# A change to a kernel

A Trainium2 kernel in raw Bass. Each change is traced through the code before it is run; then its result is given, and at the end why.

## The inputs

From the reference program:

~~~python
D_MODEL = 1024
BATCH = 1
SEQ = 256
DEPTH = 2
NSA_HEADS = 8
NSA_KV_GROUPS = 2
NSA_HPG = NSA_HEADS // NSA_KV_GROUPS
NSA_HEAD_DIM = 64
NSA_WIDTH = NSA_HEADS * NSA_HEAD_DIM
NSA_KV_WIDTH = NSA_KV_GROUPS * NSA_HEAD_DIM
NSA_N_KV = 6
CMP_BLOCK = 32
CMP_STRIDE = 16
SEL_BLOCK = 64
SEL_TOP_N = 16
WINDOW = 512
NSA_QBLOCK = 64
POOL_WINDOWS = (2, 4, 8, 16)
POOL_GROUPS = len(POOL_WINDOWS)
POOL_WIDTH = D_MODEL - NSA_WIDTH
POOL_GROUP_DIM = POOL_WIDTH // POOL_GROUPS
A_IN = NSA_WIDTH + NSA_N_KV * NSA_KV_WIDTH + 3 * NSA_HEADS + POOL_WIDTH
GLA_HEADS = 4
GLA_KEY_WIDTH = D_MODEL // 2
GLA_VAL_WIDTH = D_MODEL
GLA_DK = GLA_KEY_WIDTH // GLA_HEADS
GLA_DV = GLA_VAL_WIDTH // GLA_HEADS
GLA_GATE_RANK = 16
GLA_TAU = 16.0
GLA_CHUNK = 64
C_IN = 2 * GLA_KEY_WIDTH + 2 * GLA_VAL_WIDTH + GLA_GATE_RANK
D_FF = 4 * D_MODEL
N_EVEN = (DEPTH + 1) // 2
N_ODD = DEPTH // 2
ALPHA = (2 * DEPTH) ** 0.25
BETA = (8 * DEPTH) ** -0.25
LN_EPS = 1e-5
MASK_VALUE = -1e30
DEPTH_2 = 1
def setup_inputs(seed=0):
    out = dict(first_inputs(seed))
    for name, value in second_inputs(seed + 1).items():
        if name != "x":
            out[name + "_2"] = value
    return out
def setup_inputs(seed=0):
    import zlib
    import numpy as np
    out = dict(_drawn_inputs(seed))
    spreads = {}
    factors = {'a_cmp_pos': 8.0,
     'a_cmp_b1': 21.903,
     'c_gate_b': 5.487,
     'dn_norm_g_2': 2.846,
     'sgu_ln_g_2': 6.026,
     'sgu_ln_b_2': 37.303,
     'spatial_b_2': 2.9,
     'router_group_b_2': 6.204,
     'router_expert_b_2': 32.968,
     'ln2_b_2': 2.858}
    for name, (base, spread) in spreads.items():
        noise = np.random.default_rng([zlib.crc32(name.encode()), seed]).standard_normal(out[name].shape)
        drawn = base * np.exp(spread * noise) if base else spread * noise
        out[name] = __import__('jax').numpy.asarray(drawn.astype(out[name].dtype))
    for name, factor in factors.items():
        out[name] = (out[name] * factor).astype(out[name].dtype)
    return out
~~~

## The kernel

This version passes the check below. Parts that the changes do not touch are left out, as marked.

~~~python
from contextlib import ExitStack
import concourse.bass as bass
from concourse import mybir
ALU = mybir.AluOpType
ACT = mybir.ActivationFunctionType
AX = mybir.AxisListType
F32 = mybir.dt.float32
BF16 = mybir.dt.bfloat16
F32R = mybir.dt.float32r
P = 128
T = 256
TT = T // P
D = 1024
KT = D // P
BANK = 512
PIECE = 2048
W = 256
RING = 3
PARTS = 3
# ... lines 20 to 26 left out
NFF = 16
NEXP = 16
# ... lines 29 to 34 stand in the diff
LEVELS = 7
def build(nc, A, out):
    def bc(ap, shape):
        return ap.broadcast_to(shape)
    with ExitStack() as ctx:
        def sb(name, shape, dt=F32):
            return ctx.enter_context(nc.sbuf_tensor(name, shape, dt))
        sems = {}
        def S(name):
            if name not in sems:
                sems[name] = ctx.enter_context(nc.semaphore(name))
            return sems[name]
        PS = ctx.enter_context(nc.psum_tensor("PS", [P, 8, BANK], F32))
        ring = sb("ring", [P, RING, PIECE])
        w_hi = sb("w_hi", [P, PARTS, PIECE], F32R)
        w_lo = sb("w_lo", [P, PARTS, PIECE], F32R)
        xt = sb("xt", [P, TT, D])
        x_both = sb("x_both", [P, 2, KT, T], F32R)
        x_hi, x_lo = x_both[:, 0], x_both[:, 1]
# ... lines 54 to 57 left out
        ident = sb("ident", [P, P])
# ... lines 59 to 76 left out
        def narrow_view(t, name):
            o, n = NARROW[name]
# ... lines 79 to 85 stand in the diff
        in_group = sb("in_group", [P, TT, GROUPS], BF16)
        first = sb("first", [P, 1], mybir.dt.int32)
# ... lines 88 to 100 left out
        expert = sb("expert", [P, 13584], F32R)
# ... lines 102 to 180 left out
        s_y = carve(0, 8, T)
        u_u, u_v = carve(DB, TT, D), carve(13324, TT, D)
# ... lines 183 to 191 stand in the diff
        e_PT = expert[:, 12288:13568].rearrange("p (s n) -> p s n", s=SLOT_TILES)
        e_cl = expert[:, 13568:13584].rearrange("p (t a e) -> p t a e", t=TT, a=2)
        e_sg, e_h = carve(13584, 2, T), carve(14096, 2, T)
        e_lg = carve(14608, TT, 20)
        e_sm = carve(14656, 16, TT, 4)
        e_el = carve(14784, TT, 16)
        e_c = carve(14816, SLOT_TILES, PER_GROUP)
        e_of = carve(14836, 4, GROUPS)
        r_hi, r_lo = ((expert[:, 6144 + i * D:6144 + (i + 1) * D], o[:, KT // 2:].rearrange("p k n -> p (k n)")) for i, o in enumerate((o_hi, o_lo)))
        e_hi, e_lo = (t[:, 0:TT] for t in (o_hi, o_lo))
        def by_k(ap):
            return ap.rearrange("p (k q) -> p k q", k=KT)
        chunks = []
        def cols(pre, src, c0, n, first=0):
# ... lines 206 to 208 left out
        def paired(pre, src, c0, n, first=0):
# ... lines 210 to 212 left out
        def rowsof(pre, src, r0, n, first=0):
# ... lines 214 to 248 left out
        for hb in range(2):
# ... lines 250 to 254 left out
            else:
                paired("gs", wi, UV + 3072, 4)
                paired("uv", wi, UV + 1024 + 2 * W, 2, 6)
        paired("uv", wi, UV, 4)
# ... lines 259 to 285 stand in the diff
        split = [name for name, _ in chunks if name != "cmp_w1"]
        part = {name: m for m, name in enumerate(split)}
        first_expert = [name[0] for name, _ in chunks].index("gu")
        slots = [n % RING for n in range(first_expert)]
# ... lines 290 to 292 left out
        before = []
        for n, slot in enumerate(slots):
            before.append(held.get(slot))
            held[slot] = n
        def ring_at(n):
# ... lines 298 to 304 stand in the diff
            return t[:, n, :].rearrange("p (k n) -> p k n", k=KT)
        def rowview(t, n):
            return t[:, n, :].rearrange("p (k n) -> p k n", k=2)
        def arrived(eng, name):
            s, v = landed[name]
            eng.wait_ge(S(f"weights{s}"), v)
        use, used = {}, [0] * 8
# ... lines 312 to 315 left out
        def claim(pe, name, bank):
            n = used[bank]
            used[bank] += 1
            use[name] = bank, n
            if n:
                pe.wait_ge(S(f"evac{bank}"), n)
            return PS[:, bank, :]
        def close(ins, name, chunk=None):
            bank, n = use[name]
            ins.then_inc(S(f"full{bank}"), 1)
            pieces_for[name] = reached[0]
            filled_by[name] = len(filled)
            if chunk is not None:
                release[chunk] = f"full{bank}", n + 1
        def full(eng, name):
            bank, n = use[name]
            eng.wait_ge(S(f"full{bank}"), n + 1)
            return PS[:, bank, :]
        def evacuated(ins, name):
            ins.then_inc(S(f"evac{use[name][0]}"), 1)
        def read_out(eng, name):
            bank, n = use[name]
            eng.wait_ge(S(f"evac{bank}"), n + 1)
# ... lines 339 to 344 left out
        def _(pe):
            passed = [0]
            mm = nc.tensor.matmul
            def flat(ap):
                return ap.rearrange("p a b -> p (a b)")
            def spent(ins, chunk):
                passed[0] += 1
                ins.then_inc(S("w_spent"), 1)
                release[chunk] = "w_spent", passed[0]
            def take(chunk):
                m = part[chunk]
                reached[0] = m + 1
                pe.wait_ge(S("pieces_split"), m + 1)
                return m % PARTS
            def take_high(chunk):
                m = part[chunk]
                reached[0] = m + 1
                pe.wait_ge(S("hi_split"), m + 1)
                return m % PARTS
            def take_low(chunk):
                pe.wait_ge(S("pieces_split"), part[chunk] + 1)
            def high_products(out, w, x, token, first):
                for i in range(2):
                    a, b = (x[i], w) if token else (w, x[i])
                    mm(out, a, b, start=first and i == 0, stop=False, skip_group_check=True)
            def low_product(out, w, x, token, last):
                a, b = (x[0], w) if token else (w, x[0])
                return mm(out, a, b, start=False, stop=last, skip_group_check=True)
# ... lines 373 to 493 left out
                def rounded(t, b):
                    if (t, b) == (0, 1):
                        pe.wait_ge(S("x_hi"), l + 1)
                    else:
                        pe.wait_ge(S("x_hi_direct"), 3 * l + 2 * t + b + (t == 0))
# ... lines 499 to 581 left out
            def advance(steps, n=None):
                for i, _ in enumerate(steps):
                    if i + 1 == n:
                        return
# ... lines 586 to 724 left out
            def gathered(out, r, k, slots, first):
                for t in range(TT):
# ... lines 727 to 824 stand in the diff
                        claim(pe, ("m5", t, half), out_bank(t, half))
                    out = PS[:, out_bank(t, half), :]
                    for s in tiles:
                        read_out(pe, ("y", s, half))
                        for i, y in enumerate(e_y[s]):
# ... lines 830 to 836 stand in the diff
            for j in range(4):
# ... lines 838 to 1266 left out
            def kept_busy(n):
                for _ in range(n):
                    mm(PS[:, 5, :].rearrange("p (a b) -> p a b", a=4), identb[:], maskb[:].unsqueeze(1).broadcast_to([P, 4, P]), start=True, stop=True)
# ... lines 1270 to 1273 left out
            router_logits(1)
            kept_busy(1)
# ... lines 1276 to 1324 stand in the diff
                advance(gate_up(e, 0))
# ... lines 1326 to 1334 stand in the diff
                    last_down(t, half)
                    spread(t, (SLOT_TILES - 1,), last=True, halves=(half,))
# ... lines 1337 to 1339 left out
        def _(ve):
            v = nc.vector
            steps = [0]
            def after(ins):
                steps[0] += 1
                ins.then_inc(S("vec_step"), 1)
                ve.wait_ge(S("vec_step"), steps[0])
            pieces = [0]
            def split_ahead(n, ahead=PARTS - 1):
                while pieces[0] < min(n + ahead, len(split)):
                    m = pieces[0]
                    pieces[0] += 1
                    ve.wait_ge(S("hi_split"), m + 1)
                    v.tensor_tensor(w_lo[:, m % PARTS], ring_at(index[split[m]]), w_hi[:, m % PARTS].bitcast(F32), ALU.subtract)\
                        .then_inc(S("pieces_split"), 1)
            def bank(name, ahead=PARTS - 1):
                split_ahead(pieces_for[name], ahead)
                return full(ve, name)
# ... lines 1358 to 1360 left out
            def flat(ap):
                return ap.rearrange("p a b -> p (a b)")
# ... lines 1363 to 1443 left out
            v.memset(cst[:, 0:1], LN_EPS)
            v.memset(cst[:, 1:2], NORM_EPS)
# ... lines 1446 to 1454 stand in the diff
                v.memset(a_kk[64 * g:64 * g + 64, 1 - g], 0.0)
                v.memset(a_kc[64 * g:64 * g + 64, 1 - g], 0.0)
# ... lines 1457 to 1459 left out
            halves = [slice(h * PIECE // 2, (h + 1) * PIECE // 2) for h in range(2)]
            ve.wait_ge(S("first_weights"), 16)
            v.tensor_copy(w_hi[:, 0, halves[0]], ring[:, 0, halves[0]]).then_inc(S("first_hi"), 1)
            for h in range(2):
# ... lines 1464 to 1467 left out
                ve.wait_ge(S("hi_split" if h else "first_hi"), 1)
# ... lines 1469 to 1636 left out
                evacuated(v.tensor_copy(flat(c_S[:, 2 * j:2 * j + 2]), ps), ("gu", j))
# ... lines 1638 to 1880 left out
            def sm(i, n=4):
                return e_sm[:, i, :, 0:n]
# ... lines 1883 to 1894 left out
            grp = e_el.rearrange("p t (g j) -> p t g j", g=4)
# ... lines 1896 to 1927 stand in the diff
            v.tensor_tensor(sm(11), sm(11), one(12), ALU.mult)
            after(v.reciprocal(sm(14, 1), sm(14, 1)))
            after(v.tensor_tensor(sm(8), sm(8), sm(11), ALU.add))
# ... lines 1931 to 1979 stand in the diff
            a = nc.scalar.activation
            steps = [0]
            def after(ins):
                steps[0] += 1
                ins.then_inc(S("act_step"), 1)
                act.wait_ge(S("act_step"), steps[0])
            pieces = [0]
            def split_ahead(n, ahead=PARTS - 1):
                while pieces[0] < min(n + ahead, len(split)):
# ... lines 1989 to 1991 left out
                    if m >= PARTS:
                        sem, value = release[split[m - PARTS]]
                        act.wait_ge(S(sem), value)
                    a(w_hi[:, m % PARTS], ring_at(index[split[m]]), ACT.Copy).then_inc(S("hi_split"), 1)
            def bank(name, ahead=PARTS - 1):
                split_ahead(pieces_for[name], ahead)
                return full(act, name)
# ... lines 1999 to 2004 left out
            def flat(ap):
                return ap.rearrange("p a b -> p (a b)")
# ... lines 2007 to 2328 left out
            for j in range(4):
                ps = bank(("gT", j))
                a(flat(x_hi[:, 2 * j:2 * j + 2]), ps, ACT.Copy).then_inc(S("gated_hi"), 1)
            for j in range(4):
                ps = bank(("yT", j)).rearrange("p (k t) -> p k t", k=4)
                a(o_hi[:, 4 * (j // 2):4 * (j // 2) + 4, j % 2 * P:(j % 2 + 1) * P], ps, ACT.Copy).then_inc(S("y_hi"), 1)
# ... lines 2335 to 2337 left out
            def rounded_r(t):
                act.wait_ge(S("xt_ready"), 4 * TT + t + 1)
                a(r_hi[t], xt[:, t], ACT.Copy).then_inc(S("r_hi"), 1)
# ... lines 2341 to 2345 left out
            turned_half(0, 0)
# ... lines 2347 to 2352 stand in the diff
            n_norm[0] += 1
# ... lines 2354 to 2411 stand in the diff
            gp = nc.gpsimd
            steps = [0]
            def after(ins):
                steps[0] += 1
                ins.then_inc(S("pool_step"), 1)
                pool.wait_ge(S("pool_step"), steps[0])
# ... lines 2418 to 2420 left out
            def load_affine(n, rows=gb):
                for i in range(2):
                    gp.dma_start(rows[:, i, :], AFF[n][i].unsqueeze(0).broadcast_to([P, D])).then_inc(S("affine"), 16)
# ... lines 2424 to 2430 left out
            gp.tensor_copy(identb[:], ident[:]).then_inc(S("identity"), 1)
# ... lines 2432 to 2496 left out
            gp.dma_start(gw2[16:17, :], A["c_gate_b"]).then_inc(S("gate_w"), 16)
# ... lines 2498 to 2514 left out
            gp.dma_start(u_w, A["spatial_w_2"][0].rearrange("g t s -> t g s")).then_inc(S("sp_w"), 16)
            pool.wait_ge(S("sp_w"), 16)
            gp.affine_select(out=u_w, in_=u_w, compare_op=ALU.is_ge, fill=0.0, base=0, pattern=[[0, 8], [-1, P]],
                             channel_multiplier=1).then_inc(S("sp_w_masked"), 1)
# ... lines 2519 to 2525 stand in the diff
            for t in range(TT):
                sp.dma_start(xt[:, t], A["x"][0, t * P:(t + 1) * P, :]).then_inc(S(f"x_in{t}"), 16)
            def load_vectors():
                sp.wait_ge(S("rows_zero"), 1)
                loads = []
                def load(dst, src):
                    loads.append(sp.dma_start(dst, src).then_inc(S("vectors"), 16))
# ... lines 2533 to 2545 left out
            def load_small():
                def load(dst, src, done="small"):
                    sp.dma_start(dst, src).then_inc(S(done), 16)
# ... lines 2549 to 2558 left out
                load(brt[:, 4:20], A["router_expert_b_2"].broadcast_to([P, 16]))
# ... lines 2560 to 2567 stand in the diff
                else:
# ... lines 2569 to 2582 stand in the diff
                        sp.wait_ge(S(f"full{cmp_used[0]}"), cmp_used[1] + 1)
                if n == 0:
                    (_, src, _), = parts
                    for h, name in enumerate(("first_weights", "weights0")):
                        dst = ring[:, 0, h * PIECE // 2:(h + 1) * PIECE // 2].rearrange("p (k n) -> p k n", n=W)
# ... lines 2588 to 2594 stand in the diff
                        load_expert(what, e, k0, kn, ring_at(n), first_group)
                    continue
                for where, src, (k, c) in parts:
# ... lines 2598 to 2602 left out
                    sp.dma_start(dst, src).then_inc(S(f"weights{slots[n]}"), 16)
# ... lines 2604 to 2629 left out
~~~

## The check

Each version is built for the chip and then run in the instruction-level simulator with its race detector on. The run must end, and the outputs must be finite and agree with the reference within bounds. A version can fail by a data race, a semaphore race, a deadlock, NaN or inf, wrong values, a read of memory that it has not written, or a refusal by the build. The simulator fills memory that was never written with NaN and refuses most reads of bytes that still belong to an earlier tile.

## Change 1, to the kernel above

~~~diff
--- before.py
+++ after.py
@@ -29,6 +29,7 @@
 GROUPS = 4
 PER_GROUP = NEXP // GROUPS
 SLOT_TILES = GROUPS + 1
+STEPS = SLOT_TILES * PER_GROUP
 VECTORS = 16 * 14
 SMALL = 16 * 8
 FIRST_SMALL = 16 * 3
@@ -79,7 +80,7 @@
             return t[:, o:o + KT * n].rearrange("p (k n) -> p k n", n=n)
         slot_no = sb("slot_no", [P, SLOT_TILES * P])
         counts = sb("counts", [P, 2, GROUPS])
-        shifts = sb("shifts", [P, GROUPS, GROUPS])
+        moved_by = sb("moved_by", [P, GROUPS])
         start_of = sb("start_of", [P, GROUPS], BF16)
         trib = sb("trib", [P, P], BF16)
         onesb = sb("onesb", [P, P], BF16)
@@ -183,9 +184,10 @@
         u_w, u_wT = carve(DB + 2048, 8, P), carve(DB + 3072, 8, P)
         s_abT = carve(11276, T)
         xs_hi, xs_lo = (expert[:, o:o + KT * 3 * P].rearrange("p (k n) -> p k n", k=KT) for o in (0, 3072))
-        e_y = [(x_hi[:].rearrange("p (t h) n -> p t h n", t=TT)[:, i].rearrange("p h n -> p (h n)"),
-                x_lo[:].rearrange("p (t h) n -> p t h n", t=TT)[:, i].rearrange("p h n -> p (h n)")) for i in range(TT)]
-        e_y += [(expert[:, o:o + D], expert[:, o + D:o + 2 * D]) for o in (6144, 8192, 10240)]
+        in_x = [(x_hi[:].rearrange("p (t h) n -> p t h n", t=TT)[:, i].rearrange("p h n -> p (h n)"),
+                 x_lo[:].rearrange("p (t h) n -> p t h n", t=TT)[:, i].rearrange("p h n -> p (h n)")) for i in range(TT)]
+        in_arena = [(expert[:, o:o + D], expert[:, o + D:o + 2 * D]) for o in (6144, 8192, 10240)]
+        e_y = [in_arena[0], in_x[0], in_x[1], in_arena[1], in_arena[2]]
         e_P = expert[:, 8192:9472].rearrange("p (t n) -> p t n", t=TT)
         e_xT = carve(10240, KT, T)
         e_lT = carve(14864, P, p=20)
@@ -259,27 +261,19 @@
         paired("yd", A["w_dn_out_2"][0], 0, 4)
         paired("yg", A["w_sgu_out_2"][0], 0, 4)
         rowsof("sout", A["w_out_2"][0], 0, 4)
-        for e in range(NEXP):
+        for e in range(STEPS):
             for h in range(2):
-                ks = [(KT // 2 * h, KT // 2)] if (e, h) != (0, 0) else [(0, 2), (2, 2)]
-                chunks.append((("gu", 2 * e + h), [(what, (e, k0), (kn, W)) for k0, kn in ks for what in ("gate", "up")]))
+                chunks.append((("gu", 2 * e + h), [(what, (e, KT // 2 * h), (KT // 2, W)) for what in ("gate", "up")]))
             if e:
                 chunks.append((("ed", e - 1), [("down", (e - 1, 0), (2, D))]))
-        chunks.append((("ed", NEXP - 1), [("down", (NEXP - 1, 0), (2, D))]))
-        def place(largest, g):
-            i = (g - largest) % GROUPS
-            return i + 1 if i else 0
-        def tiles_of(e):
-            return (0, 1) if e < PER_GROUP else (e // PER_GROUP + 1,)
+        chunks.append((("ed", STEPS - 1), [("down", (STEPS - 1, 0), (2, D))]))
+        def tile_of(e):
+            return e // PER_GROUP
         def slot_x(x_, xs, s):
             return x_[:, :, s * P:(s + 1) * P] if s < TT else xs[:, :, (s - TT) * P:(s - TT + 1) * P]
-        last_of = [PER_GROUP * (i + 1) - 1 for i in range(GROUPS - 1)] + [NEXP - 2]
-        def parity(e, s):
-            return s if s < TT else e % 2
-        def h_count(e, s):
-            return sum(len(tiles_of(i)) for i in range(e)) + (s == 1) + 1
+        last_of = [PER_GROUP * (i + 1) - 1 for i in range(SLOT_TILES - 1)] + [STEPS - 2]
         def y_bank(s, half):
-            return 4 + 2 * (s if s < TT else s % 2) + half
+            return 4 + 2 * (s % 2) + half
         def out_bank(t, half):
             return ((6, 7), (0, 2))[t][half]
         index = {name: n for n, (name, _) in enumerate(chunks)}
@@ -298,7 +292,7 @@
             return ring[:, slots[n], :] if slots[n] < RING else ring_e[:, 0:PIECE]
         landed, count = {}, [0] * (RING + 1)
         for n, (name, parts) in enumerate(chunks):
-            count[slots[n]] += 32 if name == ("gu", 0) else 16 * len(parts)
+            count[slots[n]] += 16 * len(parts)
             landed[name] = slots[n], count[slots[n]]
         release = {}
         def colview(t, n):
@@ -727,98 +721,78 @@
                     ins = mm(out, r[t][:, k * P:(k + 1) * P], e_P[:, t, slots], start=first and t == 0, stop=t == TT - 1, skip_group_check=True)
                 return ins
             def gate_up(e, half):
-                if (e, half) == (0, 0):
-                    n = part[("gu", 0)] % PARTS
-                    pe.wait_ge(S("first_high"), 1)
+                s = tile_of(e)
+                n = take_high(("gu", 2 * e + half))
+                wh, wl = (w[:, n, :].rearrange("p (u k n) -> p k u n", u=2, k=KT // 2) for w in (w_hi, w_lo))
+                xh, xl = slot_x(x_hi, xs_hi, s), slot_x(x_lo, xs_lo, s)
+                ps = PS[:, use[("gate_up", e)][0], :] if half else claim(pe, ("gate_up", e), e % 2)
+                ps = ps.rearrange("p (u n) -> p u n", u=2)
+                if e == 0:
+                    for what in ("x0h", "x0l"):
+                        read_out(pe, (what, half))
+                for k in range(KT // 2):
+                    high_products(ps, wh[:, k], tuple(t[:, KT // 2 * half + k, :] for t in (xh, xl)), True, (half, k) == (0, 0))
+                yield
+                take_low(("gu", 2 * e + half))
+                for k in range(KT // 2):
+                    ins = low_product(ps, wl[:, k], (xh[:, KT // 2 * half + k, :],), True, half == 1 and k == KT // 2 - 1)
+                if half:
+                    close(ins, ("gate_up", e), ("gu", 2 * e + 1))
                 else:
-                    n = take_high(("gu", 2 * e + half))
-                wh, wl = (w[:, n, :].rearrange("p (u k n) -> p k u n", u=2, k=KT // 2) for w in (w_hi, w_lo))
-                tiles = tiles_of(e)
-                todo = [(low, s) for low in range(2) for s in tiles] if e == 0 else [(low, s) for s in tiles for low in range(2)]
-                for low, s in todo:
-                    if low:
-                        ps = PS[:, use[("gu", e, s)][0], :]
-                        if s == tiles[0]:
-                            take_low(("gu", 2 * e + half))
-                    else:
-                        ps = PS[:, use[("gu", e, s)][0], :] if half else claim(pe, ("gu", e, s), parity(e, s) + 2 * (e == 1))
-                    ps = ps.rearrange("p (u n) -> p u n", u=2)
-                    xh, xl = slot_x(x_hi, xs_hi, s), slot_x(x_lo, xs_lo, s)
-                    for k in range(KT // 2):
-                        x = tuple(t[:, KT // 2 * half + k, :] for t in (xh, xl))
-                        if (e, s, low) == (0, 0, 0) and k % 2 == 0:
-                            for what in ("x0h", "x0l"):
-                                read_out(pe, (what, KT // 4 * half + k // 2))
-                            if (half, k) == (0, 2):
-                                take_high(("gu", 0))
-                        if low:
-                            ins = low_product(ps, wl[:, k], x, True, half == 1 and k == KT // 2 - 1)
-                        else:
-                            high_products(ps, wh[:, k], x, True, (half, k) == (0, 0))
-                    if low and half:
-                        close(ins, ("gu", e, s), ("gu", 2 * e + 1) if s == tiles[-1] else None)
-                    elif low and s == tiles[-1]:
-                        spent(ins, ("gu", 2 * e))
-                    yield
+                    spent(ins, ("gu", 2 * e))
+                yield
             def rest_gathered(k):
                 for i, (what, r) in enumerate((("xsh", r_hi), ("xsl", r_lo))):
                     ps = claim(pe, (what, k), 4 + 2 * (k % 2) + i)
-                    close(gathered(ps[:, 0:3 * P], r, k, slice(T, SLOT_TILES * P), True), (what, k))
+                    close(gathered(ps, r, k, slice(P, SLOT_TILES * P), True), (what, k))
             def placement_turned(j):
-                ps = claim(pe, ("PT", j), j % 2)
+                ps = claim(pe, ("PT", j), 6 + j % 2)
                 for i in range(2 * j, min(2 * j + 2, SLOT_TILES)):
                     for t in range(TT):
                         o = (i - 2 * j) * T + t * P
                         ins = nc.tensor.transpose(ps[:, o:o + P], e_P[:, t, i * P:(i + 1) * P].bitcast(F32), ident[:])
                 close(ins, ("PT", j))
-            def hidden_spread(e, s):
-                read_out(pe, ("gu", e, s))
-                ps = claim(pe, ("hT", e, s), 2 + parity(e, s))
+            def hidden_spread(e):
+                read_out(pe, ("gate_up", e))
+                ps = claim(pe, ("hidden_T", e), 2 + e % 2)
                 for k in range(2):
-                    ins = mm(ps[:, k * T:(k + 1) * T], e_h[:, parity(e, s), k * P:(k + 1) * P], e_PT[:, s].bitcast(F32), start=True, stop=True)
-                close(ins, ("hT", e, s))
+                    ins = mm(ps[:, k * T:(k + 1) * T], e_h[:, e % 2, k * P:(k + 1) * P], e_PT[:, tile_of(e)].bitcast(F32), start=True, stop=True)
+                close(ins, ("hidden_T", e))
             def last_down(t, half):
-                n = take(("ed", NEXP - 1))
+                n = take(("ed", STEPS - 1))
                 wh, wl = rowview(w_hi, n), rowview(w_lo, n)
-                read_out(pe, ("hT", NEXP - 1, SLOT_TILES - 1))
+                read_out(pe, ("hidden_T", STEPS - 1))
                 for k in range(2):
                     b, c = slice(half * BANK, (half + 1) * BANK), slice(t * P, (t + 1) * P)
                     products(PS[:, out_bank(t, half), :], e_hi[:, k, c], e_lo[:, k, c], wh[:, k, b], wl[:, k, b], False, False)
             def hidden_turned(e):
-                for s in tiles_of(e):
-                    read_out(pe, ("gu", e, s))
-                    ps = claim(pe, ("hT", e, s), parity(e, s) + 2 * (e > 0))
-                    for k in range(2):
-                        ins = nc.tensor.transpose(ps[:, k * P:(k + 1) * P], e_h[:, parity(e, s), k * P:(k + 1) * P], ident[:])
-                    close(ins, ("hT", e, s))
+                read_out(pe, ("gate_up", e))
+                ps = claim(pe, ("hidden_T", e), 2 + e % 2)
+                for k in range(2):
+                    ins = nc.tensor.transpose(ps[:, k * P:(k + 1) * P], e_h[:, e % 2, k * P:(k + 1) * P], ident[:])
+                close(ins, ("hidden_T", e))
             def expert_down(e):
                 n = take_high(("ed", e))
                 wh, wl = rowview(w_hi, n), rowview(w_lo, n)
-                i, j = e // PER_GROUP, e % PER_GROUP
-                for s in tiles_of(e):
-                    read_out(pe, ("hT", e, s))
-                    c = slice(parity(e, s) * P, parity(e, s) * P + P)
-                    def part_of(low, half):
+                s, c = tile_of(e), slice(e % 2 * P, e % 2 * P + P)
+                read_out(pe, ("hidden_T", e))
+                for low in range(2):
+                    if low:
+                        take_low(("ed", e))
+                    for half in range(2):
+                        if not low and e % PER_GROUP == 0:
+                            claim(pe, ("y", s, half), y_bank(s, half))
                         b, out = slice(half * BANK, (half + 1) * BANK), PS[:, y_bank(s, half), :]
                         for k in range(2):
                             h_hi, h_lo = e_hi[:, k, c], e_lo[:, k, c]
                             if low:
                                 ins = low_product(out, wl[:, k, b], (h_hi,), True, e in last_of and k == 1)
                             else:
-                                high_products(out, wh[:, k, b], (h_hi, h_lo), True, j == 0 and k == 0)
+                                high_products(out, wh[:, k, b], (h_hi, h_lo), True, e % PER_GROUP == 0 and k == 0)
                         if low and e in last_of:
-                            close(ins, ("y", s, half), ("ed", e) if half and s else None)
-                        elif (low, half) == (1, 1) and s:
+                            close(ins, ("y", s, half), ("ed", e) if half else None)
+                        elif low and half:
                             spent(ins, ("ed", e))
-                    for half in range(2):
-                        if j == 0:
-                            claim(pe, ("y", s, half), y_bank(s, half))
-                    for half in range(2):
-                        part_of(0, half)
-                    if s in (0, i + 1):
-                        take_low(("ed", e))
-                    for half in range(2):
-                        part_of(1, half)
             def spread(t, tiles, first=False, last=False, halves=(0, 1)):
                 for half in halves:
                     if first:
@@ -830,7 +804,7 @@
                             ins = mm(out, e_PT[:, s, t * P:(t + 1) * P], y[:, half * BANK:(half + 1) * BANK],
                                      start=first and (s, i) == (tiles[0], 0), stop=last and (s, i) == (tiles[-1], 1), skip_group_check=True)
                     if last:
-                        close(ins, ("m5", t, half), ("ed", NEXP - 1) if (t, half) == (1, 1) else None)
+                        close(ins, ("m5", t, half), ("ed", STEPS - 1) if (t, half) == (1, 1) else None)
             def x_ready(l):
                 pe.wait_ge(S("x_split"), 4 * (l + 2))
             pe.wait_ge(S("identity"), 1)
@@ -1276,49 +1250,60 @@
             logits_by_token(1)
             kept_busy(4)
             ps = claim(pe, "rank", 4)
-            mm(ps[:, 0:12].rearrange("p (a g) -> p a g", a=3)[:, 0:2], onesb[:], start_of[:].unsqueeze(1).broadcast_to([P, TT, GROUPS]),
-               start=True, stop=False, skip_group_check=True)
+            by_tile = ps[:, 0:4 * GROUPS].rearrange("p (a t g) -> p t a g", a=2, t=TT)
+            def counted(o, where, t, stop):
+                return mm(o, where[:], in_group[:, t].unsqueeze(1).broadcast_to([P, o.shape[1], GROUPS]), start=False, stop=stop, skip_group_check=True)
+            everyone = ps[:, 4 * GROUPS:5 * GROUPS].unsqueeze(1)
+            mm(by_tile[:, :, 1], onesb[:], start_of[:].unsqueeze(1).broadcast_to([P, TT, GROUPS]), start=True, stop=False, skip_group_check=True)
             pe.wait_ge(S("routed"), 1)
-            mm(ps[:, 0:4], trib[:], in_group[:, 0], start=False, stop=True, skip_group_check=True)
-            for o in (4, 8):
-                mm(ps[:, o:o + 4], onesb[:], in_group[:, 0], start=False, stop=False, skip_group_check=True)
+            counted(by_tile[:, 0], trib, 0, True)
+            counted(by_tile[:, 1], onesb, 0, False)
+            counted(everyone, onesb, 0, False)
             pe.wait_ge(S("routed"), 2)
-            for o, last in ((4, trib), (8, onesb)):
-                ins = mm(ps[:, o:o + 4], last[:], in_group[:, 1], start=False, stop=True, skip_group_check=True)
-            close(ins, "rank")
-            kept_busy(9)
+            counted(by_tile[:, 1], trib, 1, True)
+            close(counted(everyone, onesb, 1, True), "rank")
+            kept_busy(6)
             pe.wait_ge(S("placed"), 1)
             pe.wait_ge(S("r_hi"), TT)
-            for j in range(4):
-                for what, r, banks in (("x0h", r_hi, (6, 7, 2, 3)), ("x0l", r_lo, (4, 0, 1, 4))):
+            for j in range(2):
+                for i, (what, r) in enumerate((("x0h", r_hi), ("x0l", r_lo))):
                     if r is r_lo:
                         pe.wait_ge(S("r_split"), TT)
-                    ps = claim(pe, (what, j), banks[j])
-                    for k in (2 * j, 2 * j + 1):
-                        ins = gathered(ps[:, (k - 2 * j) * T:(k - 2 * j + 1) * T], r, k, slice(0, T), k == 2 * j)
+                    ps = claim(pe, (what, j), (6, 2)[i] + j)
+                    for k in range(4):
+                        ins = gathered(ps[:, k * P:(k + 1) * P], r, 4 * j + k, slice(0, P), k == 0)
                     close(ins, (what, j))
-            for half in range(2):
-                advance(gate_up(0, half))
             def combination_by_slot():
                 pe.wait_ge(S("combined"), 1)
-                ps = claim(pe, "ct", 6)
+                ps = claim(pe, "ct", 3)
                 for s in range(SLOT_TILES):
                     for t in range(TT):
                         ins = mm(ps[:, 8 * s:8 * s + 8], e_P[:, t, s * P:(s + 1) * P],
                                  e_cl[:, t].rearrange("p a e -> p (a e)"), start=(s, t) == (0, 0), stop=t == TT - 1, skip_group_check=True)
                 close(ins, "ct")
-            combination_by_slot()
+            halves = [gate_up(0, 0), gate_up(0, 1)]
+            for _ in range(2):
+                for g in halves:
+                    next(g)
             pe.wait_ge(S("placed"), 2)
+            rest_gathered(0)
+            rest_gathered(1)
             for half in range(2):
-                for i, _ in enumerate(gate_up(1, half)):
-                    rest_gathered(KT // 2 * half + i)
-                if half == 0:
-                    hidden_turned(0)
+                steps = gate_up(1, half)
+                next(steps)
+                rest_gathered(2 + 2 * half)
+                if half:
+                    combination_by_slot()
+                next(steps)
+                rest_gathered(3 + 2 * half)
+            hidden_turned(0)
+            rest_gathered(6)
+            rest_gathered(7)
             placement_turned(0)
             placement_turned(1)
             expert_down(0)
             placement_turned(2)
-            for e in range(2, NEXP):
+            for e in range(2, STEPS):
                 if e == PER_GROUP:
                     for what in ("xsh", "xsl"):
                         read_out(pe, (what, KT - 1))
@@ -1326,9 +1311,9 @@
                 hidden_turned(e - 1)
                 advance(gate_up(e, 1))
                 expert_down(e - 1)
-                if e == NEXP - 3:
+                if e == STEPS - 3:
                     spread(0, range(SLOT_TILES - 1), first=True)
-            hidden_spread(NEXP - 1, SLOT_TILES - 1)
+            hidden_spread(STEPS - 1)
             spread(1, range(SLOT_TILES - 1), first=True, halves=(0,))
             for t in range(TT):
                 for half in range(2):
@@ -1446,9 +1431,8 @@
             for i in range(GROUPS):
                 v.memset(counts[:, 0, i:i + 1], float(GROUPS - i))
                 v.memset(counts[:, 1, i:i + 1], float(i))
-                v.memset(start_of[:, i:i + 1], float(place(0, i)))
-                for g in range(GROUPS):
-                    v.memset(shifts[:, i, g:g + 1], float(P * (place(i, g) - place(0, g))))
+                v.memset(start_of[:, i:i + 1], float(i))
+                v.memset(moved_by[:, i:i + 1], float(P * (GROUPS - 1 - i)))
             v.memset(a_g1v, 0.0)
             v.memset(a_pc, 0.0)
             for g in range(2):
@@ -1896,32 +1880,42 @@
             after(v.tensor_tensor(grp, el, sm(2).unsqueeze(3).broadcast_to([P, TT, 4, 4]), ALU.mult))
             v.tensor_reduce(sm(5), e_el.rearrange("p t (g j) -> p t j g", g=4), AX.X, ALU.add)
             ps = full(ve, "rank")
-            largest, moved, shift = e_of[:, 0], e_el.rearrange("p t c -> p (t c)")[:, 0:16].rearrange("p (c g) -> p c g", c=GROUPS), e_of[:, 1]
-            after(v.scalar_tensor_tensor(largest, ps[:, 8:12], float(P) + 0.5, counts[:, 1], ALU.is_gt, ALU.mult))
-            v.tensor_reduce(first[:], largest, AX.X, ALU.max).then_inc(S("first_known"), 1)
-            after(v.scalar_tensor_tensor(moved, ps[:, 8:12].unsqueeze(2).broadcast_to([P, GROUPS, GROUPS]), float(P) + 0.5, shifts[:], ALU.is_gt, ALU.mult))
-            after(v.tensor_reduce(shift, moved.rearrange("p c g -> p g c"), AX.X, ALU.add))
-            evacuated(v.tensor_tensor(sm(1), ps[:, 0:8].rearrange("p (t g) -> p t g", t=TT), e_of[:, 1:2].broadcast_to([P, TT, 4]), ALU.add), "rank")
-            read_out(ve, "rank")
+            rank, slot = (ps[:, o:o + TT * GROUPS].rearrange("p (t g) -> p t g", t=TT) for o in (0, TT * GROUPS))
+            after(v.scalar_tensor_tensor(sm(1), rank, float(P) + 0.5, moved_by[:].unsqueeze(1).broadcast_to([P, TT, GROUPS]), ALU.is_gt, ALU.mult))
+            after(v.tensor_tensor(sm(1), slot, sm(1), ALU.add))
             after(v.tensor_tensor(sm(1), sm(1), sm(2), ALU.mult))
             after(v.tensor_reduce(sm(4, 1), sm(1), AX.X, ALU.add))
             def placed(slots):
                 for t in range(TT):
                     ins = v.tensor_scalar(e_P[:, t, slots], slot_no[:, slots], sm(4)[:, t, 0:1], None, ALU.is_equal)
                 ins.then_inc(S("placed"), 1)
-            placed(slice(0, T))
+            placed(slice(0, P))
             low_rows(1)
-            placed(slice(T, SLOT_TILES * P))
-            for j in range(4):
-                evacuated(v.tensor_copy(flat(x_lo[:, 2 * j:2 * j + 2]), full(ve, ("x0l", j))), ("x0l", j))
-            split_ahead(part[("gu", 0)] + 1, 0)
+            largest = e_of[:, 0]
+            evacuated(v.scalar_tensor_tensor(largest, ps[:, 4 * GROUPS:5 * GROUPS], float(P) + 0.5, counts[:, 1], ALU.is_gt, ALU.mult), "rank")
+            read_out(ve, "rank")
+            v.tensor_reduce(first[:], largest, AX.X, ALU.max).then_inc(S("first_known"), 1)
+            placed(slice(P, SLOT_TILES * P))
+            for j in range(2):
+                evacuated(v.tensor_copy(x_lo[:, 4 * j:4 * j + 4, 0:P], full(ve, ("x0l", j)).rearrange("p (k n) -> p k n", k=4)), ("x0l", j))
+            def rest_low(k):
+                ps = full(ve, ("xsl", k))
+                v.tensor_copy(x_lo[:, k, P:T], ps[:, 0:P])
+                evacuated(v.tensor_copy(xs_lo[:, k], ps[:, P:]), ("xsl", k))
+            def low_halves(name):
+                split_ahead(part[name] + 1, 0)
+            low_halves(("gu", 0))
+            low_halves(("gu", 1))
+            rest_low(0)
             after(v.tensor_reduce(sm(6, 1), sm(5), AX.X, ALU.max))
             after(first_of(sm(5), 7, 6, sm(8)))
             after(v.scalar_tensor_tensor(sm(9), sm(8), NEG, sm(5), ALU.mult, ALU.add))
             after(v.tensor_reduce(sm(10, 1), sm(9), AX.X, ALU.max))
             v.tensor_tensor(sm(12, 1), sm(10, 1), sm(6, 1), ALU.subtract).then_inc(S("router_arg"), 1)
             after(first_of(sm(9), 7, 10, sm(11)))
-            split_ahead(part[("gu", 1)] + 1, 0)
+            low_halves(("gu", 2))
+            rest_low(1)
+            rest_low(2)
             ve.wait_ge(S("router_exp"), 2)
             after(v.tensor_reduce(sm(14, 1), sm(3), AX.X, ALU.add))
             after(v.scalar_tensor_tensor(sm(14, 1), sm(12, 1), 1.0, sm(14, 1), ALU.add, ALU.mult))
@@ -1931,49 +1925,47 @@
             after(v.tensor_tensor(sm(8), sm(8), one(14), ALU.mult))
             after(v.tensor_copy(e_cl[:, :, 0], sm(8)))
             v.tensor_tensor(e_cl[:, :, 1], sm(8), e_cl[:, :, 0].bitcast(F32), ALU.subtract).then_inc(S("combined"), 1)
-            split_ahead(part[("gu", 2)] + 1, 0)
+            rest_low(3)
             ps = full(ve, "ct")[:, 0:8 * SLOT_TILES].rearrange("p (s a e) -> p s a e", s=SLOT_TILES, a=2)
             after(v.tensor_copy(e_c, ps[:, :, 0]))
             evacuated(v.tensor_tensor(e_c, e_c, ps[:, :, 1], ALU.add), "ct")
             read_out(ve, "ct")
             def hidden(e):
-                for s in tiles_of(e):
-                    ps = bank(("gu", e, s), PARTS - 1 if e else 1)
-                    ve.wait_ge(S("expert_silu"), h_count(e, s))
-                    evacuated(v.scalar_tensor_tensor(e_h[:, parity(e, s)], ps[:, W:], e_c[:, s, e % PER_GROUP:e % PER_GROUP + 1],
-                                                     e_sg[:, parity(e, s)], ALU.mult, ALU.mult), ("gu", e, s))
+                ps = bank(("gate_up", e), PARTS - 1 if e > 1 else 0)
+                ve.wait_ge(S("expert_silu"), e + 1)
+                evacuated(v.scalar_tensor_tensor(e_h[:, e % 2], ps[:, W:], e_c[:, tile_of(e), e % PER_GROUP:e % PER_GROUP + 1],
+                                                 e_sg[:, e % 2], ALU.mult, ALU.mult), ("gate_up", e))
             def hidden_low(e):
-                for s in tiles_of(e):
-                    ps = bank(("hT", e, s))[:, 0:T].rearrange("p (k n) -> p k n", k=2)
-                    ve.wait_ge(S("expert_hi"), h_count(e, s))
-                    c = slice(parity(e, s) * P, parity(e, s) * P + P)
-                    evacuated(v.tensor_tensor(e_lo[:, :, c], ps, e_hi[:, :, c].bitcast(F32), ALU.subtract), ("hT", e, s))
-            def rows_low(e):
-                for s in tiles_of(e):
-                    for half in range(2):
-                        b = slice(half * BANK, (half + 1) * BANK)
-                        ps = bank(("y", s, half))
-                        ve.wait_ge(S("expert_rows"), 2 * s + half + 1)
-                        evacuated(v.tensor_tensor(e_y[s][1][:, b], ps, e_y[s][0][:, b].bitcast(F32), ALU.subtract), ("y", s, half))
-            def rest_low(ks):
-                for k in ks:
-                    evacuated(v.tensor_copy(xs_lo[:, k], bank(("xsl", k), 1)[:, 0:3 * P]), ("xsl", k))
+                ps = bank(("hidden_T", e), PARTS - 1 if e > 1 else 0)[:, 0:T].rearrange("p (k n) -> p k n", k=2)
+                ve.wait_ge(S("expert_hi"), e + 1)
+                c = slice(e % 2 * P, e % 2 * P + P)
+                evacuated(v.tensor_tensor(e_lo[:, :, c], ps, e_hi[:, :, c].bitcast(F32), ALU.subtract), ("hidden_T", e))
+            def rows_low(s):
+                for half in range(2):
+                    b = slice(half * BANK, (half + 1) * BANK)
+                    ps = bank(("y", s, half))
+                    ve.wait_ge(S("expert_rows"), 2 * s + half + 1)
+                    evacuated(v.tensor_tensor(e_y[s][1][:, b], ps, e_y[s][0][:, b].bitcast(F32), ALU.subtract), ("y", s, half))
             def spread_low(e):
-                ps = bank(("hT", e, SLOT_TILES - 1)).rearrange("p (k n) -> p k n", k=2)
-                ve.wait_ge(S("expert_hi"), h_count(e, SLOT_TILES - 1))
-                evacuated(v.tensor_tensor(e_lo, ps, e_hi.bitcast(F32), ALU.subtract), ("hT", e, SLOT_TILES - 1))
+                ps = bank(("hidden_T", e)).rearrange("p (k n) -> p k n", k=2)
+                ve.wait_ge(S("expert_hi"), e + 1)
+                evacuated(v.tensor_tensor(e_lo, ps, e_hi.bitcast(F32), ALU.subtract), ("hidden_T", e))
             hidden(0)
-            rest_low(range(KT // 2))
+            low_halves(("gu", 3))
+            rest_low(4)
+            rest_low(5)
             hidden_low(0)
-            rest_low(range(KT // 2, KT))
+            rest_low(6)
+            rest_low(7)
+            low_halves(("ed", 0))
             hidden(1)
-            for e in range(2, NEXP):
+            for e in range(2, STEPS):
                 hidden_low(e - 1)
                 hidden(e)
                 if e % PER_GROUP == 0:
-                    rows_low(e - 1)
-            spread_low(NEXP - 1)
-            rows_low(NEXP - 2)
+                    rows_low(e // PER_GROUP - 1)
+            spread_low(STEPS - 1)
+            rows_low(SLOT_TILES - 1)
             last_norm(5, ALPHA2)
         @block.scalar
         def _(act):
@@ -2347,6 +2339,7 @@
             turned_half(0, 1)
             rounded_r(0)
             logits_out(0)
+            split_ahead(part[("gu", 0)] + 1, 0)
             full(act, ("m4", 1, 1))
             turned_half(1, 0)
             deviation(1)
@@ -2354,58 +2347,58 @@
             turned_half(1, 1)
             logits_out(1)
             rounded_r(1)
-            for j in range(4):
-                evacuated(a(flat(x_hi[:, 2 * j:2 * j + 2]), full(act, ("x0h", j)), ACT.Copy), ("x0h", j))
-            m = part[("gu", 0)]
-            sem, value = landed[("gu", 0)]
-            w_first, r_first = (w.rearrange("p (u k n) -> p u k n", u=2, n=W) for w in (w_hi[:, m % PARTS], ring_at(index[("gu", 0)])))
-            for h in range(2):
-                act.wait_ge(S(f"weights{sem}" if h else "first_quarters"), value if h else 32)
-                a(w_first[:, :, 2 * h:2 * h + 2], r_first[:, :, 2 * h:2 * h + 2], ACT.Copy).then_inc(S("hi_split" if h else "first_high"), 1)
-            pieces[0] += 1
+            split_ahead(part[("gu", 1)] + 1, 0)
+            for j in range(2):
+                evacuated(a(x_hi[:, 4 * j:4 * j + 4, 0:P], full(act, ("x0h", j)).rearrange("p (k n) -> p k n", k=4), ACT.Copy), ("x0h", j))
+            def rest_high(k):
+                ps = full(act, ("xsh", k))
+                a(x_hi[:, k, P:T], ps[:, 0:P], ACT.Copy)
+                evacuated(a(xs_hi[:, k], ps[:, P:], ACT.Copy), ("xsh", k))
+            def rounded(name):
+                split_ahead(part[name] + 1, 0)
+            def gate(e):
+                ps = bank(("gate_up", e), PARTS - 1 if e > 1 else 0)
+                a(e_sg[:, e % 2], ps[:, 0:W], ACT.Silu).then_inc(S("expert_silu"), 1)
+            def hidden_high(e):
+                ps = bank(("hidden_T", e), PARTS - 1 if e > 1 else 0)[:, 0:T].rearrange("p (k n) -> p k n", k=2)
+                a(e_hi[:, :, e % 2 * P:e % 2 * P + P], ps, ACT.Copy).then_inc(S("expert_hi"), 1)
+            def rows_high(s):
+                for half in range(2):
+                    ps = bank(("y", s, half))
+                    a(e_y[s][0][:, half * BANK:(half + 1) * BANK], ps, ACT.Copy).then_inc(S("expert_rows"), 1)
+            def placement_out(j):
+                ps = full(act, ("PT", j))
+                n = min(2, SLOT_TILES - 2 * j)
+                evacuated(a(flat(e_PT[:, 2 * j:2 * j + n]), ps[:, 0:n * T], ACT.Copy), ("PT", j))
+            rounded(("gu", 2))
             act.wait_ge(S("router_arg"), 1)
             a(e_sm[:, 3], e_sm[:, 3], ACT.Exp).then_inc(S("router_exp"), 1)
-            split_ahead(part[("gu", 1)] + 1, 0)
+            rest_high(0)
             act.wait_ge(S("router_arg"), 2)
             a(e_sm[:, 12, :, 0:1], e_sm[:, 12, :, 0:1], ACT.Exp).then_inc(S("router_exp"), 1)
+            rest_high(1)
+            rest_high(2)
+            rounded(("gu", 3))
             a(cst[:, 3:4], cst[:, 0:1], ACT.Silu)
-            split_ahead(part[("gu", 2)] + 1, 0)
-            def gate(e):
-                for s in tiles_of(e):
-                    ps = bank(("gu", e, s))
-                    a(e_sg[:, parity(e, s)], ps[:, 0:W], ACT.Silu).then_inc(S("expert_silu"), 1)
-            def hidden_high(e):
-                for s in tiles_of(e):
-                    ps = bank(("hT", e, s))[:, 0:T].rearrange("p (k n) -> p k n", k=2)
-                    c = slice(parity(e, s) * P, parity(e, s) * P + P)
-                    a(e_hi[:, :, c], ps, ACT.Copy).then_inc(S("expert_hi"), 1)
-            def rows_high(e):
-                for s in tiles_of(e):
-                    for half in range(2):
-                        ps = bank(("y", s, half))
-                        a(e_y[s][0][:, half * BANK:(half + 1) * BANK], ps, ACT.Copy).then_inc(S("expert_rows"), 1)
-            def rest_high(ks):
-                for k in ks:
-                    evacuated(a(xs_hi[:, k], bank(("xsh", k), 1)[:, 0:3 * P], ACT.Copy), ("xsh", k))
-            def placement_out(j):
-                ps = bank(("PT", j))
-                n = min(2, SLOT_TILES - 2 * j)
-                evacuated(a(flat(e_PT[:, 2 * j:2 * j + n]), ps[:, 0:n * T], ACT.Copy), ("PT", j))
             gate(0)
-            rest_high(range(KT // 2))
+            rest_high(3)
+            rounded(("ed", 0))
+            rest_high(4)
+            rest_high(5)
             hidden_high(0)
-            rest_high(range(KT // 2, KT))
+            rest_high(6)
+            rest_high(7)
             gate(1)
             for j in range(3):
                 placement_out(j)
-            for e in range(2, NEXP):
+            for e in range(2, STEPS):
                 hidden_high(e - 1)
                 gate(e)
                 if e % PER_GROUP == 0:
-                    rows_high(e - 1)
-            ps = bank(("hT", NEXP - 1, SLOT_TILES - 1)).rearrange("p (k n) -> p k n", k=2)
+                    rows_high(e // PER_GROUP - 1)
+            ps = bank(("hidden_T", STEPS - 1)).rearrange("p (k n) -> p k n", k=2)
             a(e_hi, ps, ACT.Copy).then_inc(S("expert_hi"), 1)
-            rows_high(NEXP - 2)
+            rows_high(SLOT_TILES - 1)
             layer_norm(5, last=True)
         @block.gpsimd
         def _(pool):
@@ -2519,7 +2512,7 @@
             read_out(pool, ("yd", 3))
             load_affine(5)
             pool.wait_ge(S("xt_ready"), 5 * TT)
-            read_out(pool, ("gu", 1, 1))
+            read_out(pool, ("gate_up", 1))
             load_affine(6)
         @block.sync
         def _(sp):
@@ -2560,8 +2553,8 @@
                 load(adt[:, 0], A["a_log_2"].broadcast_to([P, 8]))
                 load(adt[:, 1], A["dt_bias_2"].broadcast_to([P, 8]))
             def load_expert(what, e, k0, kn, ring_part, first_group):
-                group = (first_group + e // PER_GROUP) % GROUPS
-                src = A[f"expert_w_{what}_2"][0][bass.ds(group * PER_GROUP + e % PER_GROUP, 1)]
+                n_ = e if e < NEXP else first_group * PER_GROUP + e % PER_GROUP
+                src = A[f"expert_w_{what}_2"][0][n_:n_ + 1] if e < NEXP else A[f"expert_w_{what}_2"][0][bass.ds(n_, 1)]
                 if what == "down":
                     sp.dma_start(ring_part.rearrange("p (k n) -> p k n", k=2), src.rearrange("e (k p) n -> p (e k) n", p=P))\
                         .then_inc(S(f"weights{slots[n]}"), 16)
@@ -2569,14 +2562,14 @@
                     o = PIECE // 2 * (what == "up")
                     sp.dma_start(ring_part[:, o:o + PIECE // 2].rearrange("p (k n) -> p k n", n=W)[:, k0 % (KT // 2):k0 % (KT // 2) + kn, :],
                                  src.rearrange("e (k p) n -> p (e k) n", p=P)[:, k0:k0 + kn, :])\
-                        .then_inc(S("first_quarters" if (e, k0, kn) == (0, 0, 2) else f"weights{slots[n]}"), 16)
+                        .then_inc(S(f"weights{slots[n]}"), 16)
             first_group = None
             small = load_small()
             for n, (name, parts) in enumerate(chunks):
                 if n == RING:
                     load_vectors()
                 if n >= RING:
-                    name_before = chunks[n - RING if before[n] is None else before[n]][0]
+                    name_before = chunks[before[n]][0] if before[n] is not None else ("sout", 0) if n > first_expert else chunks[n - RING][0]
                     if name_before in part:
                         sp.wait_ge(S("pieces_split"), part[name_before] + 1)
                     else:
@@ -2588,7 +2581,7 @@
                         sp.dma_start(dst, src[:, h * KT // 2:(h + 1) * KT // 2, :]).then_inc(S(name), 16)
                     continue
                 if name[0] in ("gu", "ed"):
-                    if first_group is None:
+                    if first_group is None and parts[0][1][0] == NEXP:
                         sp.wait_ge(S("first_known"), 1)
                         first_group = sp.value_load(first[0:1, 0:1], min_val=0, max_val=GROUPS - 1)
                     for what, (e, k0), (kn, _) in parts:
~~~

### Trace

1. Hunks in order.
- New `STEPS` = 5·4 = 20. `shifts` becomes `moved_by` [P,4].
- `e_y` is reordered: arena 6144, `x` halves 0 and 1, arena 8192, arena 10240.
- Chunks now cover 20 steps, with `tile_of`, a new `last_of` and `y_bank`. `landed` for `("gu", 0)` is counted plainly.
- PE: `gate_up`, `rest_gathered`, `hidden_*`, `expert_down`, rank matmuls, the x0 gathers and the startup order; banks 0 to 7.
- Vector: constants, slot arithmetic, `placed`, `rest_low`, `low_halves`. Scalar: earlier splits, `rest_high`.
- Pool: waits on `("gate_up", 1)`. Sync: static expert indices until e=16, and a new `name_before`.

2. Is the routing arithmetic right? The first matmul starts columns 8..15 with 128·g. `by_tile[:, 0]` has columns 0..3 and 8..11: `trib` overwrites the first, whose bits are clear, and adds to the second. `by_tile[:, 1]` has 4..7 and 12..15, and `everyone` has 16..19. Only one `start=True` touches bank 4. The Trainium skill's PSUM page gives exactly this overwrite-or-add per column.
Vector: rank above 128.5 adds 128·(3−g), so rank 129 of group g becomes 128g+129+384−128g = 513, the first slot of tile 4. With 256 tokens only one group can exceed 128. `largest` is that group's index, and steps 16..19 load `first_group * PER_GROUP + e % PER_GROUP`, at most 15. The values agree.

3. Are the operands legal? `rank` and `slot` are single PSUM inputs beside SBUF `moved_by` or `sm(1)`, so no instruction has two PSUM tensors. `moved_by` is memset for i=0..3. Bank 4 is freed by the `largest` instruction, the last reader of `ps` on vector.

4. Gathers: x0h j=0,1 use banks 6,7 and x0l banks 2,3. Four k blocks of 128 fill 512 columns, with start only at k==0, t==0. `rest_gathered` covers slots 128..640, 512 columns: 128 go to `x_hi[:, k, P:T]` and 384 to `xs_hi[:, k]`. Widths match. The evacuation increment sits on the second copy of one in-order engine, whose queue is strict FIFO by the skill's PSUM page.

5. Banks at startup. k=0 takes 4,5 (after rank and `kept_busy`, the latter PE itself); k=1 takes 6,7 after x0h. k=2 waits for k=0, k=3 for k=1, k=4 for k=2. `ct` takes 3 after x0l 1. hidden_T 0 takes 2 after x0l 0. PT0 and PT1 take 6,7 after xsh 7 and xsl 7, PT2 takes 6 after PT0, and y(0) takes 4,5 after k=6. gate_up 0 and 1 take 0 and 1. Every claim has one `evacuated`.

6. Can startup deadlock? Scalar splits gu0 before `full(act, ("m4", 1, 1))`. Slot m−3 is sout1, a chunk used no later than the final m4 product that the next line awaits, so this wait adds little. gu1 and gu2 wait for sout2 and sout3.
Vector lows gu0, gu1, then rest 0. PE runs high gu0, high gu1, low gu0, low gu1; then rest 0 and 1, high gu2, rest 2, low gu2, rest 3, high gu3, rest 4, `ct`, low gu3, rest 5.
Vector's `low_halves(("gu", 2))` precedes rest 1 and 2 and meets no PE block: rest 2 needs only rest 0. `combined` comes before `rest_low(3)`, so `ct` can run. Scalar's gu3 waits for gu0's `spent`, which PE has passed. rest 5 needs rest 3, which scalar does after `gate(0)`, itself needing only gate_up 0. `hidden(0)` waits for `ct` and the silu, then gu3's low half follows. No circle appears.

7. Transition into the loop: does someone split gu4? hidden_T 1 closes after gate_up(2,0), so `pieces_for` is part(gu4)+1. `bank(("hidden_T", 1), 0)` on both engines splits gu4 before `full`. `gate(2)` asks two ahead: gu5 replaces gu3, ed1 replaces ed0, gu6 replaces gu4. gu4 is spent in gate_up(2,0), whose low half vector gives in `hidden_low(1)` without waiting for scalar's gu6. This closes.

8. Middle trip, e=8. `hidden_turned(7)` writes bank 3 and gate_up 8 bank 0, after gate_up 6's evacuation. `e_hi` column half 1 for e=7 replaces e=5's; expert_down(5) was issued in trip 6, before hidden_turned(7), and matmuls complete in order. `expert_silu` ≥ e+1 and `expert_hi` ≥ e+1 match one increment per step, so scalar and vector never read one bank together.

9. Does `e_y` overwrite live data? y(0) goes to 6144..8192, over `r_hi[0]` and `r_lo[0]`; all gathers precede expert_down(0). y(1) goes to `x_hi[:, 0:4]`, holding tiles 0 and 1, last read by gate_up 7, before y(1) closes in expert_down(7). y(2) takes `x_hi[:, 4:8]` later. y(3) covers `e_P`, whose last readers were the PT transposes. y(4) covers the dead `e_xT`. The old order would have overwritten tile 1's columns with y(0); the new list avoids it.

10. Last trips. e=17: `spread(0, range(4))` claims 6,7 after y(3), evacuated by `rows_low(3)` at vector's trip 16. y(4) sits in 4,5 and closes at e=18 by `last_of`. hidden_T 19 uses bank 3; out banks 0 and 2 follow gate_up 18 and hidden_T 18. `expert_hi` reaches 19+1 = 20, which `spread_low(19)` awaits.

11. Sync. gu0 has two parts, 32 increments, and `landed` counts 32. `first_quarters` and `first_high` lose both their increments and waits. `first_known` is awaited at `("gu", 32)`, the first chunk with e=16, ahead of any use of `first_group`. Static slices `n_:n_+1` keep the shape.

12. `name_before`: when slot `RING` was never held and n > first_expert, the wait is now on `("sout", 0)` rather than chunk n−3. Is `ring_e` free by then? Sync has also waited for the predecessors of the chunks before it. Where `ring_e` lies and how slots are assigned is left out, so its former readers cannot be checked. This wait is weaker than before and is the main opening.

13. Pool: `read_out(("gate_up", 1))` takes the place of `("gu", 1, 1)`, again an evacuation after step 1, and `xt_ready` is unchanged.

14. Weighing: routing, banks, release order and counters all close. The riskiest new access is the `ring_e` load, ordered only by the `("sout", 0)` wait and sync's earlier waits; a data race there is the leading alternative. The next riskiest, `e_y[1]` over `x_hi`, is closed by `bank(("y", s, half))`. The forecast is a pass.

Verdict before the run: it passes the check (chance of passing: 75 in 100).

### Result

The version passed the check. It also gave the right result on a Trainium2 chip.

## Why change 1 passed

A near version deadlocked:

~~~text
DeadlockException: Deadlock detected!
simulate(): machine quiescent with 29 timeline(s) still parked — deadlock:
  core 0 I-10149: parked on SemWait { wait: SyncWait { sync_type: semaphore, id: 104, ant_name: Some("full1"), wait_mode: sem_ge_imm, wait_value: Some(9), wait_reg: None }, receive_overhead_ns: 8 }
  core 0 I-11471: parked on SemWait { wait: SyncWait { sync_type: semaphore, id: 139, ant_name: Some("hidden"), wait_mode: sem_ge_imm, wait_value: Some(18), wait_reg: None }, receive_overhead_ns: 8 }
[cut]
~~~

From that version to this one (the hunks that bear on the fault; 4 others are left out):

~~~diff
--- before.py
+++ after.py
@@ -726,5 +726,5 @@
                 wh, wl = (w[:, n, :].rearrange("p (u k n) -> p k u n", u=2, k=KT // 2) for w in (w_hi, w_lo))
                 xh, xl = slot_x(x_hi, xs_hi, s), slot_x(x_lo, xs_lo, s)
-                ps = PS[:, use[("gu", e)][0], :] if half else claim(pe, ("gu", e), e % 2)
+                ps = PS[:, use[("gate_up", e)][0], :] if half else claim(pe, ("gate_up", e), e % 2)
                 ps = ps.rearrange("p (u n) -> p u n", u=2)
                 if e == 0:
@@ -738,5 +738,5 @@
                     ins = low_product(ps, wl[:, k], (xh[:, KT // 2 * half + k, :],), True, half == 1 and k == KT // 2 - 1)
                 if half:
-                    close(ins, ("gu", e), ("gu", 2 * e + 1))
+                    close(ins, ("gate_up", e), ("gu", 2 * e + 1))
                 else:
                     spent(ins, ("gu", 2 * e))
@@ -1932,13 +1932,13 @@
             read_out(ve, "ct")
             def hidden(e):
-                ps = bank(("gu", e), PARTS - 1 if e > 1 else 0)
+                ps = bank(("gate_up", e), PARTS - 1 if e > 1 else 0)
                 ve.wait_ge(S("expert_silu"), e + 1)
                 evacuated(v.scalar_tensor_tensor(e_h[:, e % 2], ps[:, W:], e_c[:, tile_of(e), e % PER_GROUP:e % PER_GROUP + 1],
-                                                 e_sg[:, e % 2], ALU.mult, ALU.mult), ("gu", e))
+                                                 e_sg[:, e % 2], ALU.mult, ALU.mult), ("gate_up", e))
             def hidden_low(e):
-                ps = bank(("hT", e), PARTS - 1 if e > 1 else 0)[:, 0:T].rearrange("p (k n) -> p k n", k=2)
+                ps = bank(("hidden_T", e), PARTS - 1 if e > 1 else 0)[:, 0:T].rearrange("p (k n) -> p k n", k=2)
                 ve.wait_ge(S("expert_hi"), e + 1)
                 c = slice(e % 2 * P, e % 2 * P + P)
-                evacuated(v.tensor_tensor(e_lo[:, :, c], ps, e_hi[:, :, c].bitcast(F32), ALU.subtract), ("hT", e))
+                evacuated(v.tensor_tensor(e_lo[:, :, c], ps, e_hi[:, :, c].bitcast(F32), ALU.subtract), ("hidden_T", e))
             def rows_low(s):
                 for half in range(2):
@@ -2358,8 +2358,8 @@
                 split_ahead(part[name] + 1, 0)
             def gate(e):
-                ps = bank(("gu", e), PARTS - 1 if e > 1 else 0)
+                ps = bank(("gate_up", e), PARTS - 1 if e > 1 else 0)
                 a(e_sg[:, e % 2], ps[:, 0:W], ACT.Silu).then_inc(S("expert_silu"), 1)
             def hidden_high(e):
-                ps = bank(("hT", e), PARTS - 1 if e > 1 else 0)[:, 0:T].rearrange("p (k n) -> p k n", k=2)
+                ps = bank(("hidden_T", e), PARTS - 1 if e > 1 else 0)[:, 0:T].rearrange("p (k n) -> p k n", k=2)
                 a(e_hi[:, :, e % 2 * P:e % 2 * P + P], ps, ACT.Copy).then_inc(S("expert_hi"), 1)
             def rows_high(s):
~~~

The easiest place to break is the naming of PSUM claims. `claim` runs `use[name] = bank, n`, and `close` sets `pieces_for[name]`. A name claimed twice in the PE program keeps only its last entry. The vector and scalar programs are traced afterwards, and they look up that entry.

An earlier phase already owns such a name: `evacuated(v.tensor_copy(flat(c_S[:, 2 * j:2 * j + 2]), ps), ("gu", j))`. The kernel before the change was protected by its three-part key `("gu", e, s)`. Dropping `s` would have made the keys equal. This version claims `("gate_up", e)`, so the earlier entry survives. Chunk names such as `("gu", 2 * e + 1)` live in other tables and do no harm.

The near version claimed `("gu", e)` on bank `e % 2`. The early reader of `("gu", 1)` would then wait on bank 1 at the expert's count, while PE needs that early evacuation first. The parked wait on `full1` for 9 is likely downstream. Which reader it belongs to is open: the message does not name the code line, the early phase's claims are left out, and the scalar `split_ahead` also waits on `full` semaphores through `release`, up to the count that `pieces_for[name]` gives. `hidden` at 18 is likely downstream.

No earlier `("hT", ...)` two-part key is printed, so whether that rename was needed is open (not run alone). The rule comes from the code.

The trace in hindsight. The forecast was right. No single step decided it: steps 5 to 8 and 10 recount correctly for banks, pieces and counters, but none asks whether a new claim name already exists. Step 13 met the renamed key and checked only its meaning, so the risk that broke the near version stayed unexamined.

Step 12 rested on left-out lines about `ring_e`. The pass under the race detector settles that doubt for the simulated run. Step 6 guessed that the `sout` chunks are used by the awaited m4 product, and step 2's "first slot of tile 4" rests on an unprinted `slot_no`. The pass bears both out in outcome only.

To carry over. When a change shortens or renames keys of a table filled while one engine's program is traced and read while another's is, search the whole kernel for an earlier use of the same key, here `("gu", j)`.
